# A change to a kernel

A Trainium2 kernel in raw Bass. Each change is traced through the code before it is run; then its result is given, and at the end why.

## The inputs

From the reference program:

~~~python
D_MODEL = 1024
BATCH = 1
SEQ = 1024
DEPTH = 2
DEC_BATCH = 8
DEC_SEQ = 1
PAST_LEN = 4096
PAGE_SIZE = 128
HEAD_DIM = 64
ROT_DIM = HEAD_DIM // 4
ROPE_THETA = 500000.0
DILATED_GROUPS = ((128, 1), (512, 4), (2048, 16))
N_GROUPS_A = len(DILATED_GROUPS)
N_HEADS_A = D_MODEL // HEAD_DIM
N_HEADS_B = D_MODEL // HEAD_DIM
N_KV_HEADS_B = 2
GQA_B = N_HEADS_B // N_KV_HEADS_B
WINDOW_B = 128
BLOCK_B = 128
D_FF = 2816
CONV_W = 3
N_MIXERS = 2
N_LAYERS_A = (DEPTH + 1) // 2
N_LAYERS_B = DEPTH // 2
ALPHA = (2.0 * DEPTH) ** 0.25
BETA = (8.0 * DEPTH) ** -0.25
LN_EPS = 1e-5
NEG_INF = -1e30
SCALE = 1.0 / math.sqrt(HEAD_DIM)
kernel_name = "hybrid_dilated_swa_sink_convffn_step"
~~~

The reference program's inputs, by name, type and shape:

~~~text
x_prompt: float32 [1, 1024, 1024]
x_sample: float32 [8, 1, 1024]
cache_a1: float32 [1, 8, 2, 128, 16, 64]
cache_a2: float32 [1, 8, 2, 512, 16, 64]
cache_a3: float32 [1, 8, 2, 2048, 16, 64]
cache_b: float32 [1, 8, 2, 128, 2, 64]
state_ffn: float32 [2, 8, 2, 2816]
w_qkv_a: float32 [1, 1024, 9216]
w_o_a: float32 [1, 1024, 1024]
w_qkv_b: float32 [1, 1024, 1280]
b_qkv_b: float32 [1, 1280]
sinks_b: float32 [1, 16]
w_o_b: float32 [1, 1024, 1024]
b_o_b: float32 [1, 1024]
w_up: float32 [2, 1024, 5632]
conv_w: float32 [2, 3, 2816]
conv_b: float32 [2, 2816]
w_down: float32 [2, 2816, 1024]
ln_g: float32 [2, 2, 1024]
ln_b: float32 [2, 2, 1024]
~~~

## The kernel

This version passes the check below. Parts that the changes do not touch are left out, as marked.

~~~python
import math
from contextlib import ExitStack
import numpy as np
import concourse.bass as bass
from concourse import mybir
F32 = mybir.dt.float32
F32R = mybir.dt.float32r
ALU = mybir.AluOpType
ACT = mybir.ActivationFunctionType
AX_X = mybir.AxisListType.X
P = 128
D = 1024
SEQ = 1024
NS = 8
T = SEQ + NS
PAST = 4096
HD = 64
# ... lines 18 to 21 left out
NG = len(GROUPS)
DIL = [d for _, d in GROUPS]
# ... lines 24 to 26 left out
DFF = 2816
# ... lines 28 to 31 left out
KT = D // P
PAIRS = NH // 2
QT = SEQ // P
FT = DFF // P
CHUNKS = ((0, 352), (352, 352), (704, T - 704))
NCH = len(CHUNKS)
CW = 352
KEYS = 128
def f32(ap):
    return ap.bitcast(F32)
def need(eng, sem, count):
    if isinstance(count, int) and count <= 0:
        return
    eng.wait_ge(sem, count)
# ... lines 46 to 63 left out
    pe.matmul(out, w_hi, x_hi, start=first, stop=False)
    pe.matmul(out, w_hi, x_lo, start=False, stop=False)
    return pe.matmul(out, w_lo, x_hi, start=False, stop=last)
# ... lines 67 to 99 left out
def mixer_a(nc, x_hi, x_lo, dram, s_roll):
    ctx = ExitStack()
    sems = []
    with ctx:
        def sb(name, shape, dt=F32):
            return ctx.enter_context(nc.sbuf_tensor("a_" + name, shape, dt))
        def ps(name):
            return ctx.enter_context(nc.psum_tensor("a_" + name, [P, 512], F32))
        def sem(name):
            return semaphore(nc, "a_" + name, sems)
        raw = sb("raw", [P, 2, KT, P])
        v = sb("v", [P, QT, P])
        vt = sb("vt", [P, T])
# ... lines 113 to 117 left out
        ev = sb("ev", [P, 2, CW])
        rot = sb("rot", [P, CW])
        qp = sb("qp", [P, 2, CW])
        sp = sb("sp", [P, 2, 2, 2, 2 * P])
# ... lines 122 to 135 left out
        with ExitStack() as lent:
            def sb_lent(name, shape, dt=F32R):
                return lent.enter_context(nc.sbuf_tensor("a_" + name, shape, dt))
            w_hi = sb_lent("w_hi", [P, 2, KT, P])
            w_lo = sb_lent("w_lo", [P, 2, KT, P])
# ... lines 141 to 149 left out
        pv_bank = ps("pv")
# ... lines 151 to 153 left out
        w_in = [sem("w_in0"), sem("w_in1")]
        s_whi, s_wlo, s_gemm, s_evac = (sem(x) for x in ("whi", "wlo", "gemm", "evac"))
        s_shuf, s_t1, s_t2, s_qp, s_kq = (sem(x) for x in ("shuf", "t1", "t2", "qp", "kq"))
        kq_out = [sem("kq_out0"), sem("kq_out1")]
        s_vout, s_vtr, s_vev = (sem(x) for x in ("vout", "vtr", "vev"))
        s_scores, s_masked, s_probs, s_ptr, s_pt, s_pv, s_oev = (
# ... lines 160 to 165 left out
        s_dmin, s_dexp, s_dstep, s_dnorm, s_dtr, s_dpts, s_dn, s_dfin, s_dpn, s_dom, s_dot = (
            sem("d_" + x) for x in ("min", "exp", "step", "norm", "tr", "pts", "dn", "fin", "pn", "om", "ot"))
        k_unit = units_kv[:, 8]
        ring = [units_kv[:, k] for k in (9, 10, 11, 12)] + [raw[:, 0]]
# ... lines 170 to 177 left out
        vs = flat[:, 0:192].rearrange("p (g m s) -> p g m s", g=NG, m=PAIRS)
# ... lines 179 to 189 left out
        pts = vt[:, 0:768].rearrange("p (h g r) -> p h g r", h=2, g=NG)
        flat_qp = qp[:, :, :].rearrange("p a b -> p (a b)")
        pn = flat_qp[:, 0:192].rearrange("p (g m s) -> p g m s", g=NG, m=PAIRS)
        ot, ot2 = (flat_qp[:, a:a + 64].rearrange("p (m s) -> p m s", m=PAIRS) for a in (192, 256))
        om = cos[:, 0:D]
# ... lines 195 to 235 left out
        def fetch_stats(queue, q, arrived, *which):
            need(queue, s_stout, q * 16)
            for w in which:
                src = dram["st_scr"][w * 48:(w + 1) * 48, :].rearrange("(g h j) i -> g (h j i)", g=NG, h=2)
# ... lines 240 to 256 left out
        def _(sp_e):
# ... lines 258 to 279 left out
            def load_value(i):
# ... lines 281 to 301 left out
                src = dram[f"cache{g}"][b, 1].rearrange("(k s) f -> k s f", s=DIL[g])[:, 0, :]
# ... lines 303 to 356 left out
        def _(act):
# ... lines 358 to 387 left out
            def evacuate_o(u):
# ... lines 389 to 394 left out
                src = pv_bank[:, 0:2 * P].rearrange("p (i q) -> p i q", i=2)
# ... lines 396 to 536 left out
        def _(dve):
# ... lines 538 to 661 left out
            def ordered(ins):
                nd[0] += 1
                ins.then_inc(s_dstep, 1)
                dve.wait_ge(s_dstep, nd[0])
# ... lines 666 to 733 left out
        def _(pe):
# ... lines 735 to 780 left out
            def weigh_values(u):
# ... lines 782 to 786 left out
                for j in range(2):
                    need(pe, s_pt, 2 * u + j + 1)
                    b0 = first_key(u, j) // P
                    for b in range(b0, 2):
                        kt = 2 * s + j - 1 + b
# ... lines 792 to 934 left out
DOWN_PIECES = (8, 8, 6)
FFN_BLOCKS = UP_BLOCKS + KT * len(DOWN_PIECES)
N_BLOCKS = NCH * (KT + FFN_BLOCKS)
N_STAGES = 2 * NCH
RING = 3
# ... lines 940 to 972 left out
    for stage in range(N_STAGES - 1):
# ... lines 974 to 976 left out
def mixer_b_constants(zb):
    views, at = {}, 0
    flat = zb[:, :, :].rearrange("p m c -> p (m c)")
    for name, size in (("cos", T), ("sin", T), ("mask", 2 * P), ("ident", P), ("nsink", NH), ("bias", 2 + PAIRS)):
# ... lines 981 to 992 stand in the diff
        def sem(name):
# ... lines 994 to 1001 stand in the diff
        sq = sb("sq", [P, 2, CW])
        sums = sb("sums", [P, CW])
        sums2 = sb("sums2", [P, 2, CW])
        rstd = sb("rstd", [P, CW])
        gbuf = sb("gbuf", [P, 2, CW + 2])
        acc = sb("acc", [P, 3, CW])
# ... lines 1008 to 1015 left out
        s_const, s_bias, s_ohi, s_olo, s_set, s_next = (sem(x) for x in ("const", "bias", "ohi", "olo", "set", "next"))
        o_in = [sem(f"o_in{i}") for i in range(4)]
        w_in = [sem(f"w_in{i}") for i in range(RING)]
        s_whi, s_blk = sem("whi"), sem("blk")
        s_wlo = [sem("wlo_pool"), sem("wlo_dve")]
        s_ze, s_zx, s_z, s_add, s_rows = (sem(x) for x in ("ze", "zx", "z", "add", "rows"))
        s_gev, s_hist, s_save, s_cv, s_conv, s_silu, s_mul, s_hhi, s_hlo = (
            sem(x) for x in ("gev", "hist", "save", "cv", "conv", "silu", "mul", "hhi", "hlo"))
        s_mean, s_zc, s_sq, s_red, s_var, s_sd, s_rstd, s_norm, s_xhi, s_y, s_yodd, s_ln, s_out = (
# ... lines 1025 to 1030 stand in the diff
            return banks[z_index(kind, c, m) % 6] if kind == "o" else z_bank[m % 2]
        def before_in_bank(kind, c, m):
# ... lines 1033 to 1050 left out
                    yield tile
        def stored(stage):
# ... lines 1053 to 1061 stand in the diff
        def two(ap, k, n):
            return ap[:, 2 * k:2 * k + 2, 0:n]
# ... lines 1064 to 1066 left out
        def _(sp):
            def source(kind, m, j):
# ... lines 1069 to 1072 left out
                if kind == "p":
                    return dram["w_b"][AHEAD[m]]
# ... lines 1075 to 1081 stand in the diff
            def load_w(b):
# ... lines 1083 to 1098 stand in the diff
                if kind == "o" and m == 5 and c + 1 < NCH:
                    for q in range(4):
                        load_o(c + 1, q)
                if stored(stage_of("d", c - 1)) and kind == "g" and m == 14:
# ... lines 1103 to 1107 left out
            if not final:
                views = mixer_b_constants(zb)
                sp.wait_ge(s_blk, N_BLOCKS)
                for part, name in (("cos", "cos"), ("sin", "sin"), ("mask", "mask_b"), ("ident", "ident"), ("bias", "bias_b")):
                    sp.dma_start(views[part], dram[name]).then_inc(s_next, 16)
                sp.dma_start(views["nsink"], dram["sinks"].partition_broadcast(P)).then_inc(s_next, 16)
            need(sp, s_save, NCH * FT)
            sp.dma_start(dram["gT"][layer], gtail[:, :, :]).then_inc(s_out, 16)
# ... lines 1116 to 1122 left out
            need(sp, s_out, 16 * (1 + NCH - 1 + KT // 2 if final else 1))
            if not final:
                sp.wait_ge(s_next, 16 * 6)
        @block.scalar
# ... lines 1127 to 1138 stand in the diff
                need(act, s_blk, b)
                act.activation(out_bank("o", c, m)[:, 0:n], out_bank("o", c, m)[:, 0:n], ACT.Identity,
                               bias=bias[:, m:m + 1]).then_inc(s_ze, 1)
            def silu(c, m):
                n = CHUNKS[c][1]
                act.wait_ge(s_conv, unit(c, m) + 1)
                act.activation(acc[:, unit(c, m) % 3, 0:n], acc[:, unit(c, m) % 3, 0:n], ACT.Silu).then_inc(s_silu, 1)
# ... lines 1146 to 1152 stand in the diff
                need(act, s_conv, unit(c, m) - 1)
                need(act, s_save, unit(c, m) - 1)
                act.copy(gbuf[:, m % 2, 2:2 + n], g_bank[m % 2][:, 0:n]).then_inc(s_gev, 1)
            def squares(stage, k):
# ... lines 1157 to 1162 left out
                else:
                    if stage == N_STAGES - 1 and k == 2:
                        act.wait_ge(s_hlo, NCH * FT)
# ... lines 1166 to 1172 left out
            def high_x(stage, k):
                (off, n), part = CHUNKS[stage % NCH], stage // NCH
                act.wait_ge(s_norm, 4 * stage + k + 1)
                for m in (2 * k, 2 * k + 1):
                    if stored(stage) and stage == N_STAGES - 1 and m % 2:
                        continue
                    if stored(stage):
                        act.activation(z[stage % 2][:, m, 0:n], z[stage % 2][:, m, 0:n], ACT.Identity,
                                       scale=ln[:, part, 0, m:m + 1], bias=ln[:, part, 1, m:m + 1]).then_inc(s_y, 1)
                    else:
                        act.activation(x_hi[:, m, off:off + n], z[stage % 2][:, m, 0:n], ACT.Identity,
                                       scale=ln[:, part, 0, m:m + 1], bias=ln[:, part, 1, m:m + 1]).then_inc(s_xhi, 1)
            def norm(stage, what, k):
                if what == "square":
                    squares(stage, k)
                if what == "dev":
# ... lines 1189 to 1203 stand in the diff
                if kind == "o" and m == 6 and c + 1 < NCH:
                    for q in range(4):
                        split_o(c + 1, q)
# ... lines 1207 to 1224 left out
        def _(pool):
            pool.memset(hist[:, :, :], 0.0).then_inc(s_set, 1)
            pool.memset(mean_w[:, :], 1.0 / D).then_inc(s_set, 1)
# ... lines 1228 to 1234 stand in the diff
                if m == 0:
                    return
# ... lines 1237 to 1243 left out
                first = z[zp][:, 0, 0:n] if m == 1 else sums[:, 0:n]
                pool.tensor_tensor(sums[:, 0:n], first, z[zp][:, m, 0:n], ALU.add).then_inc(s_add, 1)
# ... lines 1246 to 1252 stand in the diff
                if what == "affine" and stored(stage) and stage == N_STAGES - 1:
                    m = 2 * k + 1
                    pool.wait_ge(s_norm, 4 * stage + k + 1)
                    pool.tensor_scalar(z[zp][:, m, 0:n], z[zp][:, m, 0:n], ln[:, part, 0, m:m + 1],
                                       ln[:, part, 1, m:m + 1], ALU.mult, ALU.add).then_inc(s_yodd, 1)
                if what == "affine" and not stored(stage):
                    for m in (2 * k, 2 * k + 1):
# ... lines 1260 to 1273 stand in the diff
                if b % 2 == 0 and N_BLOCKS <= b + 2 < n_blocks:
                    split(b + 2)
                if kind == "g":
                    if c == 0 and m == 0:
                        pool.wait_ge(s_set, 1)
                    if c > 0:
                        pool.wait_ge(s_save, unit(c - 1, m) + 1)
                    need(pool, s_conv, unit(c, m) - 1)
                    pool.tensor_copy(gbuf[:, m % 2, 0:2], hist[:, m, :]).then_inc(s_hist, 1)
                if kind == "u":
                    n = CHUNKS[c][1]
                    pool.wait_ge(s_gev, unit(c, m) + 1)
                    pool.wait_ge(s_hist, unit(c, m) + 1)
# ... lines 1287 to 1299 left out
                norm(N_STAGES - 1, what, k)
        @block.vector
# ... lines 1302 to 1313 stand in the diff
                stage = stage_of(kind, c)
                dst = z[stage % 2][:, m, 0:n]
                if m % 2 == 0 and stage >= 2:
                    if stored(stage - 2):
# ... lines 1318 to 1325 left out
                dve.scalar_tensor_tensor(out=bank, in0=f32(x_hi[:, m, off:off + n]), scalar=ALPHA,
                                         in1=bank, op0=ALU.mult, op1=ALU.add).then_inc(s_zx, 1)
# ... lines 1328 to 1335 left out
            def convolve(c, m):
# ... lines 1337 to 1343 left out
                if c == NCH - 1:
                    ins = dve.scalar_tensor_tensor(out=acc[:, unit(c, m) % 3, k:n], in0=gbuf[:, mp, 2 + k:2 + n], scalar=tap(m, 2),
                                                   in1=state[:, m, 0, :], op0=ALU.mult, op1=ALU.add)
                chain(c, m, 0, ins)
                ins = dve.scalar_tensor_tensor(out=a, in0=gbuf[:, mp, 1:1 + k], scalar=tap(m, 1), in1=a,
# ... lines 1349 to 1400 left out
            def sample_rows():
# ... lines 1402 to 1405 left out
                dve.tensor_tensor(old, old, taps_of(3), ALU.add)
                dve.tensor_tensor(new, new, taps_of(1), ALU.mult).then_inc(s_rows, 1)
# ... lines 1408 to 1419 stand in the diff
                        split_o(c + 1, q)
# ... lines 1421 to 1439 left out
        def _(pe):
# ... lines 1441 to 1455 stand in the diff
                    need(pe, s_gev, unit(c, m) - 1)
                    if c == 0 and m < 2:
                        pe.wait_ge(s_z, NCH * KT - 6 + m + 1)
                    return g_bank[m % 2], x_hi[:, :, off:off + n], x_lo[:, :, off:off + n]
                if kind == "u":
# ... lines 1461 to 1463 left out
                    return u_bank[m % 2], x_hi[:, :, off:off + n], x_lo[:, :, off:off + n]
                k0, nk = KT * j, DOWN_PIECES[j]
                if m == 0:
# ... lines 1467 to 1481 stand in the diff
                                   first and kt == 0, last_block and kt == nk - 1)
# ... lines 1483 to 1489 stand in the diff
                        pe.wait_ge(s_z, N_STAGES * KT - 1 + c)
                    for kt in range(KT):
                        cols = slice(kt * P, (kt + 1) * P)
                        last = product(pe, banks[2 * i + c][:, 0:n], w_hi[:, wp, cols], w_lo[:, wp, cols],
# ... lines 1494 to 1515 left out
            for b in range(N_BLOCKS, n_blocks):
                project_ahead(b)
# ... lines 1518 to 1524 stand in the diff
        def sb(name, shape, dt=F32):
            return ctx.enter_context(nc.sbuf_tensor("b_" + name, shape, dt))
        def sem(name):
            return semaphore(nc, "b_" + name, sems)
# ... lines 1529 to 1547 stand in the diff
        es = sb("es", [P, 3, 2, 2])
# ... lines 1549 to 1553 left out
        vs = sb("d_vs", [P, NS])
        probs = sb("d_probs", [P, 2, KEYS + 1])
        diag = sb("d_diag", [P, P])
        sel_h = sb("d_sel_h", [P, P])
# ... lines 1558 to 1577 stand in the diff
        s_shuf, s_t1, s_t2, s_qp, s_rhi, s_rlo = (sem(x) for x in ("shuf", "t1", "t2", "qp", "rhi", "rlo"))
        r_out = [sem("r_out0"), sem("r_out1")]
        s_vout, s_vtr, s_vev = (sem(x) for x in ("vout", "vtr", "vev"))
        (s_scores, s_masked, s_min, s_shift, s_probs, s_es, s_den, s_rden, s_normed, s_ptr, s_pt, s_pv,
# ... lines 1582 to 1587 stand in the diff
        NBLK = 2 + PAIRS
        PER = QT // 2
        NSTEP = PAIRS * PER
        K, Q0, V = range(3)
        WEIGHTS = AHEAD + tuple(range(3, NBLK))
        FIRST = ((V, 2), (K, 2), (Q0, 2), (3, 0), (3, 1), (3, 2))
# ... lines 1594 to 1599 stand in the diff
        def slot(b):
# ... lines 1601 to 1621 left out
            return None if c is None else c + 3
# ... lines 1623 to 1628 stand in the diff
        ctx.callback(clear, nc, sems)
        block = ctx.enter_context(nc.Block())
        @block.sync
        def _(sp_e):
            def load(b):
                need(sp_e, s_wlo, b - 4)
                sp_e.dma_start(raw[:, slot(b)], dram["w_b"][WEIGHTS[b]]).then_inc(w_in[slot(b)], 16)
            def store(r):
                off, width, n = tokens(r)
                need(sp_e, s_qp, r + 1)
# ... lines 1639 to 1650 stand in the diff
                sp_e.dma_start(dst, src).then_inc(s_dcon, 16)
            for r in (2, 4):
                store(r)
            sp_e.wait_ge(s_vout, 16)
            sp_e.dma_start(vs[:, :], dram["vT_b"][:, SEQ:T]).then_inc(s_dvs, 16)
            def cached_keys():
                sp_e.wait_ge(s_wlo, NBLK - 3)
                sp_e.dma_start(kd, dram["k_dec1"][:, :, 0, :].rearrange("b d k -> d b k")).then_inc(s_dk, 16)
            def body(s):
# ... lines 1660 to 1665 stand in the diff
                    store_o(n - 1)
# ... lines 1667 to 1683 stand in the diff
                    act.wait_ge(s_gemm, 1)
                src = (v_bank + gb)[ch]
                act.activation(vt[:, off:off + width], src[:, 0:width], ACT.Identity, bias=bias[:, AHEAD[V]:AHEAD[V] + 1]).then_inc(s_vt, 1)
            def evacuate(r):
                off, width, n = tokens(r)
                b = WEIGHTS[TURNS[r][0]]
                src = banks[HELD[r]] if r < 4 else gb[(r - 3) % 2]
# ... lines 1691 to 1695 left out
            def high(r):
# ... lines 1697 to 1706 left out
                act.copy(place(r, k_hi, q_hi), qp[:, r % 2, 0:n]).then_inc(s_rhi, 1)
            def turned_probs(s):
                for i in range(2):
# ... lines 1710 to 1712 left out
                    act.copy(pt[s % 2][:, i, c0:], pt_bank[i][:, c0:]).then_inc(s_pt, 1)
# ... lines 1714 to 1722 stand in the diff
                    w0 = first_key(s, i)
                    for h in range(2):
                        act.activation(sp[:, s % 3, i, h, w0:], sp[:, s % 3, i, h, w0:], ACT.Exp,
# ... lines 1726 to 1744 left out
            act.copy(v[:, 0:4].rearrange("p a b c -> p (a b c)"), v_bank[0][:, :]).then_inc(s_vev, 1)
            for r in (7, 8):
                high(r)
            def body(s):
# ... lines 1749 to 1751 left out
                if 0 <= s - 3:
# ... lines 1753 to 1758 stand in the diff
                        act.wait_ge(s_vtr, 2)
                        act.copy(v[:, 4:8].rearrange("p a b c -> p (a b c)"), v_bank[1][:, :]).then_inc(s_vev, 1)
                    if j == 1 and n + 5 < NBLK:
# ... lines 1762 to 1770 left out
                if s == NSTEP:
                    act.wait_ge(s_dtr, 1)
                    act.copy(pts, gemm_bank[:, 0:2 * P].rearrange("p (h c) -> p h c", h=2)).then_inc(s_dpts, 1)
            steps(body)
        @block.gpsimd
        def _(pool):
            def split(b):
# ... lines 1778 to 1783 stand in the diff
                pool.tensor_tensor(t2[:, 0:width], ev[:, r % 2, 0:width], cos[:, off:off + width],
# ... lines 1785 to 1789 left out
                pool.tensor_tensor(qp[:, r % 2, 0:width], rot[:, 0:width], t2[:, 0:width], ALU.add).then_inc(s_qp, 1)
# ... lines 1791 to 1798 left out
            def low(r):
# ... lines 1800 to 1802 left out
                pool.tensor_tensor(place(r, k_lo, q_lo), qp[:, r % 2, 0:n], f32(place(r, k_hi, q_hi)),
                                   ALU.subtract).then_inc(s_rlo, 1)
# ... lines 1805 to 1811 left out
            def body(s):
                if lowered(s) is not None:
# ... lines 1814 to 1819 stand in the diff
            steps(body)
        @block.vector
        def _(dve):
            swap = [i ^ (ROT // 2) if i < ROT else i for i in range(32)]
            def split(b):
                need(dve, s_whi, b - 2)
                dve.tensor_tensor(w_lo[:, slot(b)], raw[:, slot(b)], f32(w_hi[:, slot(b)]), ALU.subtract).then_inc(s_wlo, 1)
            def rotate(r):
# ... lines 1828 to 1830 left out
                dve.stream_shuffle(rot[:, 0:width], ev[:, r % 2, 0:width], mask=swap).then_inc(s_shuf, 1)
                need(dve, s_shuf, r + 1)
                dve.tensor_tensor(rot[:, 0:width], rot[:, 0:width], sin[:, off:off + width], ALU.mult).then_inc(s_t1, 1)
            def rotate_early(r):
                rotate(r)
                width = tokens(r)[1]
# ... lines 1837 to 1845 stand in the diff
                        need(dve, s_scores, 4 * s + 3 + h)
                        dve.tensor_tensor_reduce(out=sp[:, s % 3, i, h, w0:],
# ... lines 1848 to 1854 left out
                dve.tensor_tensor(ts[:, s % 3], nm[:, s % 3], sink, ALU.subtract).then_inc(s_shift, 1)
            def invert(s):
                need(dve, s_probs, 4 * s + 4)
                need(dve, s_es, s + 1)
                dve.tensor_tensor(den[:, s % 3], den[:, s % 3], es[:, s % 3], ALU.add).then_inc(s_den, 1)
# ... lines 1860 to 1876 left out
            def ordered(ins):
                nd[0] += 1
                ins.then_inc(s_dstep, 1)
                dve.wait_ge(s_dstep, nd[0])
# ... lines 1881 to 1901 left out
            def own_heads():
# ... lines 1903 to 1909 stand in the diff
                                             axis=AX_X)
# ... lines 1911 to 1922 stand in the diff
                    mask_scores(s)
# ... lines 1924 to 1926 left out
                if 0 <= s - 1 < NSTEP:
# ... lines 1928 to 1933 stand in the diff
                    normalise()
# ... lines 1935 to 1939 left out
        def _(pe):
# ... lines 1941 to 1954 left out
            def part(n, j):
# ... lines 1956 to 1982 left out
            def transpose_probs(s):
                for i in range(2):
                    need(pe, s_normed, 4 * s + 2 * i + 2)
                    need(pe, s_pt, 2 * (s - 1) + i + 1)
                    for b in range(first_key(s, i) // P, 2):
                        for h in range(2):
                            c = (2 * b + h) * P
                            last = pe.transpose(pt_bank[i][:, c:c + P], sp[:, s % 3, i, h, b * P:(b + 1) * P],
                                                ident[:, :])
# ... lines 1992 to 1998 stand in the diff
                    need(pe, s_pt, 2 * s + i + 1)
                    b0 = first_key(s, i) // P
                    for b in range(b0, 2):
# ... lines 2002 to 2008 stand in the diff
            def key_products():
# ... lines 2010 to 2071 left out
def roll_pieces(dram, it):
    pieces = []
    for g, rows in ((2, 8), (1, 1), (0, 1), (3, 1)):
        src, dst = (dram["cache_b"], dram["roll_b"]) if g == 3 else (dram[f"cache{g}"], dram[f"roll{g}"])
# ... lines 2076 to 2089 left out
def build(nc, dram):
    x_hi = nc.alloc_sbuf_tensor("x_hi", [P, KT, T], F32R)
    x_lo = nc.alloc_sbuf_tensor("x_lo", [P, KT, T], F32R)
    s_roll = nc.alloc_semaphore("rolled")
    mixer_a(nc, x_hi, x_lo, dram, s_roll)
# ... lines 2095 to 2105 stand in the diff
            sp.wait_ge(s_roll, 16 * ROLLS)
# ... lines 2107 to 2127 left out
        for part in (0, 32):
# ... lines 2129 to 2171 left out
    for layer, w_o in enumerate((w_o_a[0], w_o_b)):
# ... lines 2173 to 2188 left out
def kernel(**inputs):
# ... lines 2190 to 2193 left out
    dram = {k: nc.dram_tensor(k, v.shape, F32, kind="ExternalInput").ap() for k, v in ins.items()}
    dram.update({k: nc.dram_tensor(k, s, F32, kind="ExternalOutput").ap() for k, s in OUTPUTS.items()})
    dram.update({k: nc.dram_tensor(k, s, F32, kind="Internal").ap() for k, s in SCRATCH.items()})
# ... lines 2197 to 2214 left out
~~~

## The check

Each version is built for the chip and then run in the instruction-level simulator with its race detector on. The run must end, and the outputs must be finite and agree with the reference within bounds. A version can fail by a data race, a semaphore race, a deadlock, NaN or inf, wrong values, a read of memory that it has not written, or a refusal by the build. The simulator fills memory that was never written with NaN and refuses most reads of bytes that still belong to an earlier tile.

## Change 1, to the kernel above

~~~diff
--- before.py
+++ after.py
@@ -981,12 +981,14 @@
         views[name] = flat[:, at:at + size]
         at += size
     return views
-def trunk(nc, x_hi, x_lo, banks, ring, zb, dram, layer):
+def trunk(nc, x_hi, x_lo, banks, ring, zb, o_first, s_stored, dram, layer):
     ctx = ExitStack()
     sems = []
     final = layer == 1
     slots = trunk_slots(layer)
     n_blocks = len(slots)
+    ready = RING if layer == 1 else 0
+    staged = 1 if layer == 1 else 0
     with ctx:
         def sb(name, shape, dt=F32):
             return ctx.enter_context(nc.sbuf_tensor(f"t{layer}_" + name, shape, dt))
@@ -994,8 +996,8 @@
             return semaphore(nc, f"t{layer}_" + name, sems)
         g_bank, u_bank, z_bank, mean_bank, var_bank = banks[0:2], banks[2:4], banks[4:6], banks[6], banks[7]
         biased = layer == 1
-        h_hi = sb("h_hi", [P, FT, CW], F32R)
-        h_lo = sb("h_lo", [P, FT, CW], F32R)
+        h_hi = (o_first[0], sb("h_hi", [P, FT - KT, CW], F32R))
+        h_lo = (o_first[1], sb("h_lo", [P, FT - KT, CW], F32R))
         raw, w_hi, w_lo = ring
         z = [zb, sb("z", [P, KT, CW])]
         sq2 = sb("sq2", [P, 2, CW])
@@ -1025,6 +1027,12 @@
             sem(x) for x in ("mean", "zc", "sq", "red", "var", "sd", "rstd", "norm", "xhi", "y", "yodd", "lnd", "out"))
         def unit(c, m):
             return FT * c + m
+        def hidden(parts, m, n):
+            return parts[0][:, m, 0:n] if m < KT else parts[1][:, m - KT, 0:n]
+        def prepared(parity):
+            return len(range(parity, ready, 2))
+        def lowered(b):
+            return b // 2 + 1 - prepared(b % 2)
         def z_index(kind, c, m):
             return KT * stage_of(kind, c) + m
         def out_bank(kind, c, m):
@@ -1053,9 +1061,9 @@
             return final and stage >= NCH
         def o_part(c, q):
             n = CHUNKS[c][1]
-            stage = (h_hi, h_lo)[q // 2][:, 16 + 2 * (q % 2):18 + 2 * (q % 2), 0:n]
-            a = 8 * (c % 2) + 2 * q
-            return f32(stage), h_hi[:, a:a + 2, 0:n], h_lo[:, a:a + 2, 0:n]
+            stage = (h_hi, h_lo)[q // 2][1][:, KT + 2 * (q % 2):KT + 2 + 2 * (q % 2), 0:n]
+            pair = slice(2 * q, 2 * q + 2)
+            return f32(stage), h_hi[c % 2][:, pair, 0:n], h_lo[c % 2][:, pair, 0:n]
         def squared(stage, k, n):
             buf = (acc, sq2)[k - 2] if stage == N_STAGES - 1 and k > 1 else sq
             return buf[:, 0:2, 0:n]
@@ -1075,7 +1083,9 @@
                 return dram["w_down"][3 * m + j]
             def load_o(c, q):
                 off, n = CHUNKS[c]
-                need(sp, s_olo, 4 * (c - 1) + q + 1)
+                need(sp, s_olo, 4 * (c - 1 - staged) + q + 1)
+                if staged and c == 1 and q == 0:
+                    sp.wait_ge(s_stored, 16 * 3)
                 sp.dma_start(o_part(c, q)[0],
                              dram["o_scr"].rearrange("(m p) t -> p m t", p=P)[:, 2 * q:2 * q + 2, off:off + n]
                              ).then_inc(o_in[q], 16)
@@ -1083,16 +1093,18 @@
                 kind, c, m, j = slots[b]
                 n = pieces(b) * P
                 if b >= RING:
-                    need(sp, s_wlo[b % 2 if RING % 2 == 0 else 1 - b % 2], (b - RING) // 2 + 1)
+                    need(sp, s_wlo[(b - RING) % 2], lowered(b - RING))
                 sp.dma_start(raw[:, b % RING, 0:n], source(kind, m, j)[:, 0:n]).then_inc(w_in[b % RING], 16)
-            load_w(0)
-            for q in range(4):
-                load_o(0, q)
+            if not staged:
+                load_w(0)
+                for q in range(4):
+                    load_o(0, q)
             if biased:
                 sp.dma_start(bias[:, :], dram["bias_o"]).then_inc(s_bias, 16)
             for b in range(1, n_blocks):
                 kind, c, m, j = slots[b]
-                load_w(b)
+                if b >= ready:
+                    load_w(b)
                 if b == 3:
                     for dst, name in ((state[:, :, :, :], "state"), (taps[:, :, :], "taps"), (ln[:, :, :, :], "ln")):
                         sp.dma_start(dst, dram[name][layer]).then_inc(s_const, 16)
@@ -1127,12 +1139,12 @@
         def _(act):
             def split(b):
                 cols = slice(0, pieces(b) * P)
-                act.wait_ge(w_in[b % RING], 16 * (b // RING + 1))
+                act.wait_ge(w_in[b % RING], 16 * (b // RING + 1 - ready // RING))
                 need(act, s_blk, b - RING + 1)
                 act.copy(w_hi[:, b % RING, cols], raw[:, b % RING, cols]).then_inc(s_whi, 1)
             def split_o(c, q):
                 src, hi, _ = o_part(c, q)
-                act.wait_ge(o_in[q], 16 * (c + 1))
+                act.wait_ge(o_in[q], 16 * (c + 1 - staged))
                 act.copy(hi, src).then_inc(s_ohi, 1)
             def add_bias(b, c, m):
                 n = CHUNKS[c][1]
@@ -1146,7 +1158,7 @@
             def high_h(c, m):
                 n = CHUNKS[c][1]
                 act.wait_ge(s_mul, unit(c, m) + 1)
-                act.copy(h_hi[:, m, 0:n], acc[:, unit(c, m) % 3, 0:n]).then_inc(s_hhi, 1)
+                act.copy(hidden(h_hi, m, n), acc[:, unit(c, m) % 3, 0:n]).then_inc(s_hhi, 1)
             def gate_rows(b, c, m):
                 n = CHUNKS[c][1]
                 act.wait_ge(s_blk, b)
@@ -1189,15 +1201,16 @@
                     deviation(stage)
                 if what == "high":
                     high_x(stage, k)
-            split(0)
-            for q in range(4):
-                split_o(0, q)
-            split(1)
+            if not staged:
+                split(0)
+                for q in range(4):
+                    split_o(0, q)
+                split(1)
             if biased:
                 act.wait_ge(s_bias, 16)
             for b in range(n_blocks):
                 kind, c, m, j = slots[b]
-                if b + 2 < n_blocks:
+                if ready <= b + 2 < n_blocks:
                     split(b + 2)
                 if biased and tile_before(b) and tile_before(b)[0] == "o":
                     add_bias(b, *tile_before(b)[1:])
@@ -1228,7 +1241,7 @@
             pool.memset(eps[:, :], LN_EPS).then_inc(s_set, 1)
             def split(b):
                 cols = slice(0, pieces(b) * P)
-                pool.wait_ge(s_whi, b + 1)
+                pool.wait_ge(s_whi, b + 1 - ready)
                 pool.tensor_tensor(w_lo[:, b % RING, cols], raw[:, b % RING, cols],
                                    f32(w_hi[:, b % RING, cols]), ALU.subtract).then_inc(s_wlo[0], 1)
             def add_z(kind, c, m):
@@ -1246,7 +1259,7 @@
             def low_h(c, m):
                 n = CHUNKS[c][1]
                 pool.wait_ge(s_hhi, unit(c, m) + 1)
-                pool.tensor_tensor(h_lo[:, m, 0:n], acc[:, unit(c, m) % 3, 0:n], f32(h_hi[:, m, 0:n]),
+                pool.tensor_tensor(hidden(h_lo, m, n), acc[:, unit(c, m) % 3, 0:n], f32(hidden(h_hi, m, n)),
                                    ALU.subtract).then_inc(s_hlo, 1)
             def norm(stage, what, k):
                 n, zp, part = CHUNKS[stage % NCH][1], stage % 2, stage // NCH
@@ -1260,14 +1273,15 @@
                         pool.wait_ge(s_xhi, KT * stage + m + 1)
                         pool.tensor_scalar(z[zp][:, m, 0:n], z[zp][:, m, 0:n], ln[:, part, 0, m:m + 1],
                                            ln[:, part, 1, m:m + 1], ALU.mult, ALU.add).then_inc(s_y, 1)
-            split(0)
+            if not ready:
+                split(0)
             for b in range(n_blocks):
                 kind, c, m, j = slots[b]
                 if kind == "g" and m > 1:
                     low_h(c, m - 2)
                 if kind == "d" and m == 0 and j == 0:
                     low_h(c, FT - 2)
-                if b % 2 == 0 and b + 2 < N_BLOCKS:
+                if b % 2 == 0 and ready <= b + 2 < N_BLOCKS:
                     split(b + 2)
                 for tile in tile_due(b):
                     add_z(*tile)
@@ -1302,12 +1316,12 @@
         def _(dve):
             def split(b):
                 cols = slice(0, pieces(b) * P)
-                dve.wait_ge(s_whi, b + 1)
+                dve.wait_ge(s_whi, b + 1 - ready)
                 dve.tensor_tensor(w_lo[:, b % RING, cols], raw[:, b % RING, cols],
                                   f32(w_hi[:, b % RING, cols]), ALU.subtract).then_inc(s_wlo[1], 1)
             def split_o(c, q):
                 src, hi, lo = o_part(c, q)
-                dve.wait_ge(s_ohi, 4 * c + q + 1)
+                dve.wait_ge(s_ohi, 4 * (c - staged) + q + 1)
                 dve.tensor_tensor(lo, src, f32(hi), ALU.subtract).then_inc(s_olo, 1)
             def residual(kind, c, m):
                 zi, (off, n) = z_index(kind, c, m), CHUNKS[c]
@@ -1408,12 +1422,13 @@
                 dve.wait_ge(s_rows, 2)
                 dve.tensor_tensor(old, old, new, ALU.add).then_inc(s_rows, 1)
                 dve.wait_ge(s_rows, 3)
-            for q in range(4):
-                split_o(0, q)
-            split(1)
+            if not staged:
+                for q in range(4):
+                    split_o(0, q)
+                split(1)
             for b in range(n_blocks):
                 kind, c, m, j = slots[b]
-                if b % 2 == 1 and b + 2 < n_blocks:
+                if b % 2 == 1 and ready <= b + 2 < n_blocks:
                     split(b + 2)
                 if kind == "o" and m == 6 and c + 1 < NCH:
                     for q in range(4):
@@ -1441,15 +1456,16 @@
             def keep_busy(n):
                 for _ in range(n):
                     pe.matmul(var_bank[:, 0:CW], x_hi[:, 0, 0:P], x_hi[:, 1, 0:CW], start=True, stop=True)
-            keep_busy(30)
+            if not staged:
+                keep_busy(30)
             def operands(b):
                 kind, c, m, j = slots[b]
                 off, n = CHUNKS[c]
                 if kind == "o":
                     if m == 0 and c > 0:
-                        pe.wait_ge(s_olo, 4 * c + 4)
+                        pe.wait_ge(s_olo, 4 * (c - staged) + 4)
                     need(pe, s_z, before_in_bank(kind, c, m) + 1)
-                    return out_bank(kind, c, m), h_hi[:, 8 * (c % 2):8 * (c % 2) + 8, 0:n], h_lo[:, 8 * (c % 2):8 * (c % 2) + 8, 0:n]
+                    return out_bank(kind, c, m), h_hi[c % 2][:, 0:KT, 0:n], h_lo[c % 2][:, 0:KT, 0:n]
                 if kind == "g":
                     if m == 0:
                         pe.wait_ge(s_ln, 4 * (c + 1))
@@ -1467,15 +1483,16 @@
                     pe.wait_ge(s_hlo, FT * c + k0 + nk)
                 if j == 0:
                     need(pe, s_z, before_in_bank(kind, c, m) + 1)
-                return z_bank[m % 2], h_hi[:, k0:k0 + nk, 0:n], h_lo[:, k0:k0 + nk, 0:n]
+                part, a = (0, 0) if j == 0 else (1, k0 - KT)
+                return z_bank[m % 2], h_hi[part][:, a:a + nk, 0:n], h_lo[part][:, a:a + nk, 0:n]
             def multiply(b):
                 kind, c, m, j = slots[b]
                 n, nk, wp = CHUNKS[c][1], pieces(b), b % RING
                 first, last_block = kind != "d" or j == 0, kind != "d" or j == 2
-                pe.wait_ge(s_wlo[b % 2], b // 2 + 1)
+                need(pe, s_wlo[b % 2], lowered(b))
                 out, xh, xl = operands(b)
                 for kt in range(nk):
-                    if b == 0 and kt % 2 == 0:
+                    if b == 0 and kt % 2 == 0 and not staged:
                         pe.wait_ge(s_olo, kt // 2 + 1)
                     cols = slice(kt * P, (kt + 1) * P)
                     last = product(pe, out[:, 0:n], w_hi[:, wp, cols], w_lo[:, wp, cols], xh[:, kt], xl[:, kt],
@@ -1483,7 +1500,7 @@
                 last.then_inc(s_blk, 1)
             def project_ahead(b):
                 i, wp = slots[b][2], b % RING
-                pe.wait_ge(s_wlo[b % 2], b // 2 + 1)
+                pe.wait_ge(s_wlo[b % 2], lowered(b))
                 for c in range(2):
                     off, n = CHUNKS[c]
                     if i == 2:
@@ -1518,7 +1535,7 @@
             if final:
                 for what, k in LAST:
                     norm(N_STAGES - 1, what)
-def mixer_b(nc, x_hi, x_lo, banks, ring, zb, dram):
+def mixer_b(nc, x_hi, x_lo, banks, ring, zb, o_first, s_stored, dram):
     ctx = ExitStack()
     sems = []
     with ctx:
@@ -1529,19 +1546,21 @@
         raw, w_hi, w_lo = ring
         views = mixer_b_constants(zb)
         cos, sin, mask, ident, nsink, bias = (views[name] for name in ("cos", "sin", "mask", "ident", "nsink", "bias"))
+        o = sb("o", [P, 2, SEQ - CW])
+        ot = sb("d_ot", [P, PAIRS, NS])
+        o_hi, o_lo = o_first
         k_hi = sb("k_hi", [P, SEQ], F32R)
         k_lo = sb("k_lo", [P, SEQ], F32R)
         q_hi = sb("q_hi", [P, 3, SEQ], F32R)
         q_lo = sb("q_lo", [P, 3, SEQ], F32R)
         v = sb("v", [P, QT, NKV_B, HD])
-        vt = sb("vt", [P, T])
         ev = sb("ev", [P, 2, CW])
         rot = sb("rot", [P, CW])
         t2 = sb("t2", [P, CW])
         qp = sb("qp", [P, 2, CW])
         sp = sb("sp", [P, 3, 2, 2, 2 * P])
+        vt = sp[:, 1:3].rearrange("p a b c d -> p (a b c d)")[:, 0:T]
         pt = [sb(f"pt{i}", [P, 2, 4 * P]) for i in range(2)]
-        o = sb("o", [P, 2, SEQ])
         nm0 = sb("nm0", [P, 3, 2, 2])
         nm = sb("nm", [P, 3, 2, 2])
         ts = sb("ts", [P, 3, 2, 2])
@@ -1558,20 +1577,18 @@
         own = sb("d_own", [P, PAIRS, 4])
         own_x = sb("d_own_x", [P, 2, PAIRS, 4])
         dn = sb("d_dn", [P, 2, PAIRS, 4])
-        pn = sb("d_pn", [P, PAIRS, NS])
+        pn, ot2 = (t2[:, a:a + PAIRS * NS].rearrange("p (m s) -> p m s", m=PAIRS) for a in (0, PAIRS * NS))
         om2 = sb("d_om2", [P, 2, HD])
-        ot = sb("d_ot", [P, PAIRS, NS])
-        ot2 = sb("d_ot2", [P, PAIRS, NS])
         sink = sb("d_sink", [P, 1])
         dsm = sb("d_small", [P, 4, 2])
         nmx, dden, dts, des = (dsm[:, k, :] for k in range(4))
         kd = raw[:, 0, :].rearrange("p (b k) -> p b k", b=NS)
-        om, pts = (sb(name, [P, 2, P])[:, :, :] for name in ("d_om", "d_pts"))
+        flat_ev = ev[:, :, :].rearrange("p a b -> p (a b)")
+        om, pts = (flat_ev[:, a:a + 2 * P].rearrange("p (h c) -> p h c", h=2) for a in (0, 2 * P))
         kc = KEYS + 1
         gb = banks[6:8]
         gemm_bank = gb[0]
         s_bank, pt_bank, v_bank = banks[0:2], banks[2:4], banks[4:6]
-        pv_bank = v_bank[0]
         s_prep, s_vt = sem("prep"), sem("vt")
         w_in = [sem("w_in0"), sem("w_in1")]
         s_whi, s_wlo, s_gemm, s_evac = (sem(x) for x in ("whi", "wlo", "gemm", "evac"))
@@ -1582,6 +1599,7 @@
          s_oev) = (sem(x) for x in ("scores", "masked", "min", "shift", "probs", "es", "den", "rden",
                                     "normed", "ptr", "pt", "pv", "oev"))
         o_out = [sem("o_out0"), sem("o_out1")]
+        s_low = sem("low_o")
         (s_dcon, s_dk, s_dvs, s_dz, s_dkey, s_dmin, s_dexp, s_des, s_dstep, s_dnorm, s_dtr, s_dpts, s_dn, s_dval, s_dom,
          s_dfin, s_dot) = (sem("d_" + x) for x in ("con", "k", "vs", "z", "key", "min", "exp", "es", "step", "norm", "tr", "pts",
                                                    "dn", "val", "om", "fin", "ot"))
@@ -1594,6 +1612,8 @@
         LEAD = len(FIRST)
         TURNS = [(K, 0), (Q0, 0), (K, 1), (Q0, 1), (K, 2), (Q0, 2)] + [(b, ch) for b in range(3, NBLK) for ch in range(3)]
         HELD = (0, 2, 1, 3)
+        PREPARED = {18: 2, 23: 1, 26: 0}
+        SPLIT_AFTER = 3
         READY = (2, 4, 6, 6)
         EARLY = 9
         PART = 3 * 3 * KT // PER
@@ -1623,6 +1643,11 @@
         def lowered(s):
             c = projected(s - 2)
             return None if c is None else c + 3
+        def halves(s):
+            return v_bank[0][:, 2 * P * (s % 2):2 * P * (s % 2) + 2 * P]
+        def lows_by(s):
+            n, j = divmod(s, PER)
+            return 2 * n + min(j + 1, 2) if s >= 0 else 0
         def steps(body):
             for s in range(NSTEP + 3):
                 body(s)
@@ -1639,12 +1664,16 @@
                 sp_e.dma_start(dram["kT_b"][:, off:off + width], qp[:, r % 2, 0:width]).then_inc(r_out[r % 2], 16)
             def store_o(n):
                 need(sp_e, s_oev, PER * (n + 1))
-                sp_e.dma_start(dram["o_scr"][n * P:(n + 1) * P, 0:SEQ], o[:, n % 2, :]).then_inc(o_out[n % 2], 16)
+                sp_e.dma_start(dram["o_scr"][n * P:(n + 1) * P, CW:SEQ], o[:, n % 2, :]
+                               ).then_inc(o_out[n % 2] if n < PAIRS - 2 else s_stored, 16)
+            def prepare(b):
+                need(sp_e, s_wlo, NBLK - 4 if b == RING - 1 else NBLK - 3 + RING - 1 - b)
+                sp_e.dma_start(raw[:, 1], dram["w_o1"][b]).then_inc(w_in[1], 16)
             load(3)
             load(4)
             store(0)
             sp_e.wait_ge(s_vt, 3)
-            sp_e.dma_start(dram["vT_b"], vt[:, :]).then_inc(s_vout, 16)
+            sp_e.dma_start(dram["vT_b"], vt).then_inc(s_vout, 16)
             for dst, src in ((vb, dram["cache_b"][:, 1].rearrange("b k f -> k b f")), (diag[:, :], dram["diag1"]),
                              (sel_h[:, :], dram["sel_h"]), (own[:, :, :], dram["own"]), (own_x[:, :, :, :], dram["own_x"]),
                              (sink[:, :], dram["sink_rows"])):
@@ -1660,6 +1689,8 @@
                 n, j = divmod(s, PER)
                 if s == NSTEP - 9:
                     cached_keys()
+                if s in PREPARED:
+                    prepare(PREPARED[s])
                 if j == 0 and n + 5 < NBLK and s < NSTEP:
                     load(n + 5)
                 if j == 3 and n >= 1:
@@ -1667,17 +1698,20 @@
             steps(body)
             store_o(PAIRS - 1)
             sp_e.wait_ge(s_dot, 1)
-            sp_e.dma_start(dram["o_scr"].rearrange("(m p) s -> p m s", p=P)[:, :, SEQ:T], ot[:, :, :]).then_inc(s_dot, 16)
+            sp_e.dma_start(dram["o_scr"].rearrange("(m p) s -> p m s", p=P)[:, :, SEQ:T], ot[:, :, :]).then_inc(s_stored, 16)
             for i in range(2):
-                sp_e.wait_ge(o_out[i], 16 * PAIRS // 2)
+                sp_e.wait_ge(o_out[i], 16 * (PAIRS // 2 - 1))
             sp_e.wait_ge(r_out[0], 16 * len([r for r in range(0, len(TURNS), 2) if is_key(r)]))
-            sp_e.wait_ge(s_dot, 17)
         @block.scalar
         def _(act):
             def split(b):
                 act.wait_ge(w_in[slot(b)], 16 * ((b - 3) // 2 + 1))
                 act.wait_ge(s_gemm, b - 1 if b < 5 else 3 * (b - 3))
                 act.copy(w_hi[:, slot(b)], raw[:, slot(b)]).then_inc(s_whi, 1)
+            def prepare(b):
+                act.wait_ge(w_in[1], 16 * (3 + RING - b))
+                act.wait_ge(s_gemm, (LEAD + 3 * (PAIRS - 2), LEAD + 3 * (PAIRS - 3), 1)[b])
+                act.copy(w_hi[:, b], raw[:, 1]).then_inc(s_whi, 1)
             def evacuate_v(ch):
                 off, width = CHUNKS[ch]
                 if ch == 2:
@@ -1714,9 +1748,15 @@
             def evacuate_o(s):
                 n, j = divmod(s, PER)
                 need(act, s_pv, 2 * s + 2)
-                if j == 0:
+                src, a, b = halves(s), 2 * j * P, 2 * (j + 1) * P
+                if j < 2:
+                    last = act.copy(o_hi[:, n, a:min(b, CW)], src[:, 0:min(b, CW) - a])
+                if j == 1:
                     need(act, o_out[n % 2], 16 * (n // 2))
-                act.copy(o[:, n % 2, 2 * j * P:2 * (j + 1) * P], pv_bank[:, 0:2 * P]).then_inc(s_oev, 1)
+                if j > 0:
+                    first = max(a, CW)
+                    last = act.copy(o[:, n % 2, first - CW:b - CW], src[:, first - a:])
+                last.then_inc(s_oev, 1)
             def exponentials(s):
                 need(act, s_min, s + 1)
                 for i in range(2):
@@ -1753,6 +1793,8 @@
                     evacuate_o(s - 3)
                 if lowered(s) is not None:
                     high(lowered(s))
+                if s - SPLIT_AFTER in PREPARED:
+                    prepare(PREPARED[s - SPLIT_AFTER])
                 if s < NSTEP:
                     exponentials(s)
                     if s == 0:
@@ -1778,6 +1820,9 @@
                 need(pool, s_whi, b - 2)
                 need(pool, s_wlo, b - 3)
                 pool.tensor_tensor(w_lo[:, slot(b)], raw[:, slot(b)], f32(w_hi[:, slot(b)]), ALU.subtract).then_inc(s_wlo, 1)
+            def prepare(b):
+                pool.wait_ge(s_whi, NBLK - 3 + RING - b)
+                pool.tensor_tensor(w_lo[:, b], raw[:, 1], f32(w_hi[:, b]), ALU.subtract).then_inc(s_wlo, 1)
             def rotate(r):
                 off, width, n = tokens(r)
                 need(pool, s_evac, r + 1)
@@ -1814,6 +1859,8 @@
                     low(lowered(s))
                 if rotated(s) is not None:
                     rotate(rotated(s))
+                if s - SPLIT_AFTER in PREPARED:
+                    prepare(PREPARED[s - SPLIT_AFTER])
                 n, j = divmod(s, PER)
                 if s < NSTEP and j == 1 and n + 5 < NBLK:
                     split(n + 5)
@@ -1837,9 +1884,18 @@
                 need(dve, s_t1, r + 1)
                 need(dve, s_t2, r + 1)
                 dve.tensor_tensor(qp[:, r % 2, 0:width], rot[:, 0:width], qp[:, r % 2, 0:width], ALU.add).then_inc(s_qp, 1)
+            def low_o(s):
+                n, j = divmod(s, PER)
+                if j > 1:
+                    return
+                a, b = 2 * j * P, min(2 * (j + 1) * P, CW)
+                dve.wait_ge(s_oev, s + 1)
+                dve.tensor_tensor(o_lo[:, n, a:b], halves(s)[:, 0:b - a], f32(o_hi[:, n, a:b]), ALU.subtract).then_inc(s_low, 1)
             def mask_scores(s):
                 n, j = divmod(s, PER)
                 need(dve, s_ptr, 2 * (s - 2))
+                if s == 1:
+                    dve.wait_ge(s_vout, 16)
                 for i in range(2):
                     w0 = first_key(s, i)
                     for h in range(2):
@@ -1903,7 +1959,7 @@
                 dve.wait_ge(s_dval, 1)
                 for half in range(2):
                     last = dve.tensor_tensor(om[:, half], gemm_bank[:, 2 * P + half * P:3 * P + half * P], diag[:, :], ALU.mult)
-                dve.tensor_copy(pn[:, :, :].rearrange("p m s -> p (m s)"), gemm_bank[:, 0:PAIRS * NS])
+                dve.tensor_copy(t2[:, 0:PAIRS * NS], gemm_bank[:, 0:PAIRS * NS])
                 ordered(last)
                 for half in range(2):
                     last = dve.tensor_reduce(om2[:, half, :], om[:, half].rearrange("p (k d) -> p d k", k=NKV_B), op=ALU.add,
@@ -1911,12 +1967,12 @@
                 last.then_inc(s_dom, 1)
                 dve.wait_ge(s_dvs, 16)
                 dve.wait_ge(s_dom, 1)
-                ordered(dve.tensor_tensor(ot2[:, :, :], pn[:, :, :], vs[:, :].unsqueeze(1).broadcast_to((P, PAIRS, NS)),
+                ordered(dve.tensor_tensor(ot2, pn, vs[:, :].unsqueeze(1).broadcast_to((P, PAIRS, NS)),
                                           ALU.mult))
             def finish_samples():
                 dve.wait_ge(s_dfin, 1)
                 src = gemm_bank[:, PAIRS * NS:2 * PAIRS * NS].rearrange("p (m s) -> p m s", s=NS)
-                dve.tensor_tensor(ot[:, :, :], src, ot2[:, :, :], ALU.add).then_inc(s_dot, 1)
+                dve.tensor_tensor(ot[:, :, :], src, ot2, ALU.add).then_inc(s_dot, 1)
             def body(s):
                 n, j = divmod(s, PER)
                 if s < NSTEP:
@@ -1928,6 +1984,8 @@
                     invert(s - 1)
                 if rotated(s) is not None:
                     rotate(rotated(s))
+                if 0 <= s - 3:
+                    low_o(s - 3)
                 if s == NSTEP - 2:
                     smallest()
                 if s == NSTEP - 1:
@@ -1992,7 +2050,8 @@
                     last.then_inc(s_ptr, 1)
             def weigh_values(s):
                 j = s % PER
-                need(pe, s_oev, s)
+                need(pe, s_oev, s - 1)
+                need(pe, s_low, lows_by(s - 2))
                 if s == 0:
                     need(pe, s_vev, 2)
                 for i in range(2):
@@ -2002,7 +2061,7 @@
                         kt = 2 * j + i - 1 + b
                         for h in range(2):
                             c = (2 * b + h) * P
-                            last = pe.matmul(pv_bank[HD * h:HD * h + HD, P * i:P * (i + 1)], v[:, kt, h, :],
+                            last = pe.matmul(halves(s)[HD * h:HD * h + HD, P * i:P * (i + 1)], v[:, kt, h, :],
                                              pt[s % 2][:, i, c:c + P], start=(b == b0), stop=(b == 1),
                                              tile_position=(0, HD * h))
                     last.then_inc(s_pv, 1)
@@ -2095,11 +2154,13 @@
     banks = [nc.alloc_psum_tensor(f"bank{i}", [P, 512], F32) for i in range(8)]
     ring = [nc.alloc_sbuf_tensor(name, [P, RING, KT * P], dt) for name, dt in (("raw", F32), ("w_hi", F32R), ("w_lo", F32R))]
     zb = nc.alloc_sbuf_tensor("zb", [P, KT, CW], F32)
+    o_first = [nc.alloc_sbuf_tensor(name, [P, KT, CW], F32R) for name in ("o_hi", "o_lo")]
+    s_stored = nc.alloc_semaphore("stored")
     for layer in range(2):
         if layer:
-            mixer_b(nc, x_hi, x_lo, banks, ring, zb, dram)
+            mixer_b(nc, x_hi, x_lo, banks, ring, zb, o_first, s_stored, dram)
         names = {"w_o": f"w_o{layer}", "w_up": f"w_up{layer}", "w_down": f"w_down{layer}"}
-        trunk(nc, x_hi, x_lo, banks, ring, zb, {**dram, **{k: dram[v] for k, v in names.items()}}, layer)
+        trunk(nc, x_hi, x_lo, banks, ring, zb, o_first, s_stored, {**dram, **{k: dram[v] for k, v in names.items()}}, layer)
     with nc.Block() as block:
         @block.sync
         def _(sp):
~~~

### Trace

1. The hunks in order.
   - `trunk` signature: takes `o_first`, `s_stored`; sets `ready` = 3 and `staged` = 1 for layer 1.
   - `h_hi`/`h_lo`: each becomes a pair, an outside buffer of 8 tiles and a local one of 14. `hidden`, `prepared` and `lowered` index them and the weight counts; `o_part` is re-based.
   - SP, ACT, Pool, DVE and PE of `trunk`: counts shift by `ready` and `staged`; the first three weight blocks and o chunk 0 are skipped in layer 1.
   - `mixer_b` buffers: `o` is [P,2,672] and goes first with `ot`; `vt` aliases `sp[:,1:3]`; `pn`, `ot2` alias `t2`; `om`, `pts` alias `ev`.
   - `mixer_b` SP: `store_o` writes columns 352 to 1023; the last two stores and the `ot` store increment `s_stored`; `prepare` loads `w_o1`.
   - `mixer_b` ACT, Pool, DVE: `prepare`, a split `evacuate_o`, a new `low_o`.
   - PE: `pv_bank` becomes `halves(s)`, and the wait changes from `need(pe, s_oev, s)` to `s - 1` plus `s_low`.
   - `build`: allocates `o_hi`, `o_lo`, `stored`.

2. Weight counts in layer 1. `prepared(0)` = 2 and `prepared(1)` = 1. `lowered` gives b=0: -1, b=1: 0, b=2: 0, b=3: 1, b=4: 1, b=5: 2. DVE's first split is b=3 (loop b=1) and Pool's is b=4 (loop b=2), so each wait matches its own counter. `load_w(3)` needs `lowered(0)` = -1, which `need` skips; block 0 must then be free through earlier work. Its raw slot 0 was read in `mixer_b`, before that block ended. ACT waits `w_in[0]` for 16*(1+1-1) = 16, the first load. `s_whi` for b=3 is waited at 1. These close.

3. Preparation in `mixer_b`. NBLK = 10, PAIRS = 8, PER = 4, NSTEP = 32. Blocks 4, 6, 8 arrive on `w_in[1]`, if `slot` alternates as `16 * ((b - 3) // 2 + 1)` suggests: 48. `prepare(2)` waits 64, `prepare(1)` 80, `prepare(0)` 96. The SP load at step 18 waits `s_wlo` 6, which is block 8 lowered. The next waits 8, then 9, after each preceding lowering. Pool waits `s_whi` 8, 9, 10. `kd` uses raw slot 0 while these use slot 1, so cached keys survive. Closed.

4. The o path. For j=0 ACT writes `o_hi` columns 0:256. For j=1 (a=256, b=512) it writes 256:352 from src 0:96, then `o` 0:160 from src 96:256. For j=2 it writes `o` 160:416, and for j=3 416:672. All columns are covered. `low_o` covers 0:256 and 256:352, with `s_low` rising twice per pair. `lows_by(0)` = 1, `lows_by(1)` = 2, `lows_by(3)` = 2, `lows_by(4)` = 3: exact. Chunk 0 of samples is not needed, as `ot` lies at columns 1024 on.

5. Stores in flight past the block. `s_stored` receives n=6, n=7 and `ot`: 48, which `sp.wait_ge(s_stored, 16 * 3)` awaits before `load_o(1, 0)`. The earlier six stores are awaited by `16 * (PAIRS // 2 - 1)` = 48 per semaphore. Could the trunk overwrite `o` and `ot` while they are read? They occupy 5376 + 256 = 5632 bytes near the front of `mixer_b`'s space. The local `h_hi[1]` is the first visible trunk tensor, and its staging tiles begin at 8*1408 = 11264 bytes. Tiles 0:8 are written by `split_o(1, q)` after the loads, hence after the wait. That closes on the visible allocation order.

6. Chunk 2: `load_o(2,q)` needs `s_olo` 4*0+q+1, the lowering of chunk 1 part q, which was the last reader of the stage. `o_in[q]` is waited at 32, the second load. `s_ohi` is waited at 4+q+1 and PE waits for `s_olo` 8. Closed.

7. Aliased `vt`. It needs 1032 floats; `sp[:,1:3]` has 2048. The first write of `sp` slot 1 is `mask_scores(1)`, which waits `s_vout` 16 for the DMA read. PE's reads for the value transposes are awaited by ACT at s == 0 (`s_vtr` 2), and scores of step 1 come from PE, whose matmuls complete in program order. `exponentials` and later readers use what `mask_scores` wrote. `om`/`pts` on `ev` and `pn`/`ot2` on `t2` are used only in the tail, after the last rotations. No failure is visible.

8. The PV bank. `halves(s)` returns `v_bank[0][:, 2*P*(s%2) : 2*P*(s%2)+2*P]`: 256 floats of one 2 KiB bank. Even and odd steps use disjoint columns of the same bank on all partitions. Does anything keep PE's write for step s away from ACT's read for step s-1?
   - PE before `weigh_values(5)`: `s_oev` >= 4, meaning evacuations 0 to 3 are complete; `s_low` >= `lows_by(3)` = 2.
   - ACT `evacuate_o(4)`: `s_pv` >= 10, meaning products of steps 0 to 4 are complete. It reads columns 0:256.
   - PE step 5 writes columns 256:512 of that bank.
   Neither semaphore condition orders evacuation 4 against product 5.

9. Could another wait order them indirectly? PE waits `s_pt` for 2*5+i+1, incremented by `turned_probs(5)` on ACT. In ACT's body `evacuate_o(s - 3)` follows three unprinted lines, where the call to `turned_probs` may sit; if it came after evacuation in the same body, queue order would order the pair. The printed `evacuate_o(s - 3)` stands right after those lines, and the remaining printed body holds `high`, `prepare` and `exponentials`. The unprinted tail cannot be read, so ACT's order is not proven. The relaxed wait itself, though, exists only to permit evacuation of s-1 beside the product of s.

10. The second reader does not depend on that order. `low_o(4)` on DVE waits `s_oev` >= 5 and reads columns 0:256 of the bank. PE for step 5 requires only `lows_by(3)` = 2, while `low_o(4)` is increment 3. PE can therefore write columns 256:512 while DVE reads. Even were evacuation 4 complete before product 5, DVE's read starts after it, just when PE is released. `need(pe, s_low, lows_by(s - 2))` protects only the same half. Likewise ACT's `evacuate_o(5)` waits for PE alone and can read the bank beside DVE's `low_o(4)`.

11. Is a same-bank overlap at disjoint columns harmless? The Trainium skill's PSUM page says two different engines on one bank and 32-partition quadrant collide even at disjoint columns, reads included, and that guarding must be by bank and quadrant. All three use all 128 partitions here. The old line `need(pe, s_oev, s)` gave that guard. The accumulation bits themselves are sound: each group finishes before the next `start` in its quadrants, and the head halves lie in different quadrants.

12. Weighing. The ring counts, staged stores and aliases close on visible lines. The earliest fault is in the steady loop of `mixer_b`, from step 1 on: product s against `low_o(s-1)`, and probably `evacuate_o(s-1)`, in one bank without an order. No cycle appears, since every new wait looks to an earlier step. The forecast is a PSUM bank conflict reported as a data race; the remaining doubt is whether the detector treats disjoint columns of a bank as conflicting.

Verdict before the run: it fails with a data race (chance of passing: 27 in 100).

### Result

The version failed with a data race.

~~~text
PsumBankConflict: PSUM bank conflict (core 0): PE WRITE(bank4) and the earlier Activation READ(bank4) both use PSUM bank 4, partitions 0-31, and nothing orders them: the earlier instruction is Activation instruction #1827 and engine PE is only synchronized with Activation instructions through #1825.
Prior Instruction I-26694 : ACT TensorCopy wait:S[b_pv]>=2 out=[dt.float32r@o_hi_set:[[2816, 128], [1, 256]]] in=[dt.float32@bank4_set:[[512, 128], [1, 256]]]  update:S[b_oev]++1
Current Instruction I-28847 :  PE Matmult wait:S[b_pt]>=3 out=[dt.float32@bank4_set+256:[[512, 64], [1, 128]]] in=[dt.float32@b_pt1_set:[[1024, 128], [1, 128]], dt.float32@b_v_set+128:[[1024, 128], [1, 64]]] start_tensor_calc=True stop_tensor_calc=False tile_size=(128, 64) tile_position=(0, 0) 
~~~

## Trying a fix

Steps 8 to 11 found this fault. `bank4` is `v_bank[0]`: Activation #1827 is `evacuate_o(0)` reading columns 0:256, and the matmul waiting `S[b_pt]>=3` is product 1 writing from column 256. Product s must await `evacuate_o(s - 1)` and `low_o(s - 1)`; both printed waits lag one step.

~~~diff
--- before.py
+++ after.py
@@ -2051,6 +2051,6 @@
             def weigh_values(s):
                 j = s % PER
-                need(pe, s_oev, s - 1)
-                need(pe, s_low, lows_by(s - 2))
+                need(pe, s_oev, s)
+                need(pe, s_low, lows_by(s - 1))
                 if s == 0:
                     need(pe, s_vev, 2)
~~~

Product s now follows every evacuation and lowering through s - 1, so PE never meets either reader. `evacuate_o(s)` waits for product s, hence also follows `low_o(s - 1)`. `lows_by(0)` is 1 and `lows_by(-1)` is 0, so the counts close. The new risk is a cycle through DVE's body, where `mask_scores(s)` precedes `low_o(s - 3)`; likely PE issues those scores before the product. A hidden fault in the aliases or staged stores also remains possible. Chance of passing: 76 in 100.

The patched version passed the check.

The pass confirms that the two waits order product s behind both readers of step s - 1, and that no cycle follows; the patched version was not run on a chip. It cures the fault and keeps the change's buffers. It gives up the overlap of product s with those reads, so alternating columns no longer serves one. `halves(s)`, which picks the bank, is the other place to mend. That PE issues scores first was a guess at left-out lines.

## Why change 1 failed

The Trainium skill's PSUM page gives the deciding rule: two engines may not be in one bank and 32-partition quadrant at once, even at disjoint columns. Before the change, `need(pe, s_oev, s)` kept each product behind the last evacuation, and no `low_o` read the bank. A chip would be harmed if the accesses overlap in time: the page describes `PSUM_COLLISION`, status 1004 and wrong read data.

The trace in hindsight. The forecast was right. Steps 8 and 11 decided it. Step 9 left the ACT order open because lines were left out; the message settles it, since the evacuation comes after the last ACT instruction that PE is known to follow. Step 12 is loose twice. "product s against `low_o(s-1)`" "from step 1 on" is false where (s-1) % 4 is 2 or 3, because `if j > 1: return`. "every new wait looks to an earlier step" is false: `dve.wait_ge(s_oev, s + 1)` awaits its own step. The PE–DVE and ACT–DVE overlaps of step 10 are named by no message; the patched version has neither. Steps 3 and 7 leaned partly on left-out lines, `slot` and the order of the tail.

To carry over. When a single PSUM buffer is split into two halves and the writer's wait is relaxed by one step, check that the halves lie in different banks or in different 32-partition quadrants of one bank: disjoint columns of one bank and quadrant still conflict between engines.
